# A change to a kernel

A Trainium2 kernel in raw Bass. Each change is traced through the code before it is run; then its result is given, and at the end why.

## The inputs

From the reference program:

~~~python
D_MODEL = 1024
BATCH = 1
SEQ = 256
DEPTH = 1
DEC_BATCH = 1
DEC_SEQ = 1024
PAST_LEN = 128
ATTN_HEADS = 8
ATTN_KV_HEADS = 2
HEAD_DIM = 64
ATTN_Q_WIDTH = ATTN_HEADS * HEAD_DIM
ATTN_KV_WIDTH = ATTN_KV_HEADS * HEAD_DIM
WINDOW = 128
ATTN_BLOCK = 128
NUM_BUCKETS = 32
MAX_DISTANCE = 128
GMLP_WIDTH = 512
GMLP_GROUPS = 4
GMLP_CHUNK = 128
SSD_INNER = 1024
SSD_HEAD_DIM = 64
SSD_HEADS = SSD_INNER // SSD_HEAD_DIM
SSD_GROUPS = 2
SSD_STATE = 128
SSD_CONV = 3
SSD_CHUNK = 128
SSD_XBC = SSD_INNER + 2 * SSD_GROUPS * SSD_STATE
N_DIR = 2
N_BRANCH = 3
FF_DIM = 4 * D_MODEL
EPS = 1e-6
NEG_INF = -1e30
IN_WIDTHS = (ATTN_Q_WIDTH, ATTN_KV_WIDTH, ATTN_KV_WIDTH, GMLP_WIDTH, GMLP_WIDTH,
             SSD_INNER, SSD_XBC, N_DIR * SSD_HEADS, N_BRANCH * D_MODEL)
IN_PROJ = sum(IN_WIDTHS)
kernel_name = 'hybrid_bidir_encoder'
~~~

The reference program's inputs, by name, type and shape:

~~~text
x_prompt: float32 [1, 256, 1024]
x_sample: float32 [1, 1024, 1024]
rel_bias: float32 [32, 8]
norm_mix_g: float32 [1, 1024]
w_in: float32 [1, 1024, 7456]
q_norm_g: float32 [1, 64]
k_norm_g: float32 [1, 64]
attn_sink: float32 [1, 8]
gmlp_ln_g: float32 [1, 512]
gmlp_ln_b: float32 [1, 512]
w_spatial: float32 [1, 4, 128, 128]
b_spatial: float32 [1, 4, 128]
conv_w: float32 [1, 3, 1536]
conv_b: float32 [1, 1536]
dt_bias: float32 [1, 2, 16]
a_log: float32 [1, 2, 16]
d_skip: float32 [1, 16]
ssd_norm_g: float32 [1, 1024]
w_up_attn: float32 [1, 512, 1024]
w_up_gmlp: float32 [1, 512, 1024]
w_up_ssd: float32 [1, 1024, 1024]
w_out: float32 [1, 1024, 1024]
norm_ff_g: float32 [1, 1024]
w_ff1: float32 [1, 1024, 4096]
w_ff2: float32 [1, 4096, 1024]
~~~

## The kernel

This version passes the check below. Parts that the changes do not touch are left out, as marked.

~~~python
from contextlib import ExitStack, contextmanager
import numpy as np
import concourse.bass as bass
from concourse import mybir
ALU = mybir.AluOpType
ACT = mybir.ActivationFunctionType
AX = mybir.AxisListType
F32 = mybir.dt.float32
F32R = mybir.dt.float32r
P = 128
D = 1024
SEQ_P, SEQ_S = 256, 1024
T = SEQ_P + SEQ_S
NT = T // P
KD = D // P
HEADS, HD = 8, 64
# ... lines 17 to 22 left out
_, C_K, _, _, _, C_Z, C_XBC, C_DT, C_GATE = np.cumsum(
# ... lines 24 to 35 left out
B_UP_AB = B_UP_C + KD
B_OUT = B_UP_AB + KD
B_FF = B_OUT + KD
N_TILES = B_FF + 2 * FF // P
GROUPS = ((0, 512), (512, 512), (1024, 256))
def shape_constants():
# ... lines 42 to 44 left out
    masks = np.stack([ident, le, le.T, ~le.T, ~le, np.ones((P, P)),
# ... lines 46 to 58 left out
    for c in range(NT):
        first, last = c in (0, SEQ_P // P), c in (SEQ_P // P - 1, NT - 1)
# ... lines 61 to 66 left out
IDENT, LE, GE, LT, GT, ONES, HALVES = range(7)
# ... lines 68 to 70 left out
    def sem(name):
        used.append(nc.alloc_semaphore(name=name))
        return used[-1]
# ... lines 74 to 76 left out
def build_layer(nc, a, scratch):
    with ExitStack() as ctx:
        lasting = ctx.enter_context(stage_semaphores(nc))
        with stage_semaphores(nc) as sem:
            consts = load_constants(nc, a, ctx.enter_context, sem)
        ws = WeightStream(ctx, nc, lasting, a["w_tiles"], consts["masks"])
        with ExitStack() as inner:
            xn = [inner.enter_context(nc.sbuf_tensor(n, [P, KD, T], F32R)) for n in ("xn_hi", "xn_lo")]
            with nc.sbuf_tensor("bias_sb", [P, HEADS, 3 * P], F32) as bias:
# ... lines 86 to 94 left out
def load_constants(nc, a, enter, sem):
    masks = enter(nc.sbuf_tensor("masks_sb", [P, 7, P], F32))
    norm_g = enter(nc.sbuf_tensor("norm_g_sb", [P, 2, KD], F32))
    eps = enter(nc.sbuf_tensor("eps_sb", [P, 1], F32))
    landed, eps_ok = sem("consts_landed"), sem("eps_ok")
    with nc.Block() as block:
        @block.sync
        def _(sp):
            sp.dma_start(masks[:], a["masks"]).then_inc(landed, 16)
            sp.dma_start(norm_g[:], a["norm_g"]).then_inc(landed, 16)
            sp.wait_ge(landed, 32)
        @block.vector
        def _(dve):
            dve.memset(eps[:], EPS).then_inc(eps_ok, 1)
            dve.wait_ge(eps_ok, 1)
    return {"masks": masks, "norm_g": norm_g, "eps": eps}
def three_products(pe, out, w_hi, w_lo, x_hi, x_lo, first, last):
    pe.matmul(out, w_hi, x_hi, start=first, stop=False)
    pe.matmul(out, w_lo, x_hi, start=False, stop=False)
    return pe.matmul(out, w_hi, x_lo, start=False, stop=last)
class WeightStream:
    def __init__(self, ctx, nc, sem, tiles, masks):
        def sb(what, dt=F32):
            return ctx.enter_context(nc.sbuf_tensor(f"w_{what}", [P, 2, KD, P], dt))
        self.raw, self.hi, self.lo = sb("raw"), sb("hi", F32R), sb("lo", F32R)
        self.tiles, self.masks = tiles, masks
        self.raw_in = [sem(f"w_raw_in{s}") for s in range(2)]
        self.hi_done, self.split_done = sem("w_hi_done"), sem("w_split_done")
    def load(self, sp, s, n):
        if not (isinstance(n, int) and n < 2):
            sp.wait_ge(self.split_done, n - 1)
        src = self.tiles[n] if isinstance(n, int) else self.tiles[bass.ds(n, 1)].rearrange("o p c -> p (o c)")
        sp.dma_start(self.raw[:, s].rearrange("p k f -> p (k f)"), src).then_inc(self.raw_in[s], 16)
    def split(self, pool, s, n):
        pool.wait_ge(self.raw_in[s], n * 8 + (16 - 8 * s))
        pool.tensor_tensor(self.hi[:, s], self.raw[:, s],
                           self.masks[:, ONES].unsqueeze(1).to_broadcast([P, KD, P]), ALU.mult).then_inc(self.hi_done, 1)
# ... lines 132 to 137 stand in the diff
        self.ones, self.eps, self.gain = consts["masks"][:, ONES], consts["eps"][:, 0:1], gain
        self.x, self.y_hi, self.y_lo, self.total, self.x_in, self.width = x, y_hi, y_lo, total, x_in, width
        self.means = KD // width
        squares = 0 if summed else 4
        self.summed_before = summed
        self.room = ctx.enter_context(nc.sbuf_tensor(f"{name}_room", [P, squares + self.means + self.Y, 512], F32))
        self.sq, self.root = self.room[:, 0:squares], self.room[:, squares:squares + self.means]
        self.y = self.room[:, squares + self.means:]
        (self.squared, self.paired, self.summed, self.logged, self.rooted, self.y_ready, self.hi_ready,
         self.lo_even, self.lo_odd) = (sem(f"{name}_{w}") for w in (
             "squared", "paired", "summed", "logged", "rooted", "y_ready", "hi_ready", "lo_even", "lo_odd"))
    def wait_for(self, engine, g):
        engine.wait_ge(self.lo_even, KD // 2 * (g + 1))
        engine.wait_ge(self.lo_odd, KD // 2 * (g + 1))
    def totals(self, g):
        return self.total[:, self.means * g:self.means * (g + 1), 0:GROUPS[g][1]]
    def scalar(self, act):
        def squares(g):
            t0, n = GROUPS[g]
            if self.x_in is not None:
                act.wait_ge(self.x_in[g], 16)
            for k in range(KD):
                at = g * KD + k
                if at >= 4:
                    act.wait_ge(self.summed, at // 2 - 1)
                act.activation(self.sq[:, at % 4, 0:n], self.x[:, k, t0:t0 + n], ACT.Square).then_inc(self.squared, 1)
        def halves(g):
            t0, n = GROUPS[g]
            r = self.root[:, :, 0:n]
            if not self.summed_before:
                act.wait_ge(self.summed, (g + 1) * KD // 2)
            act.activation(r, self.totals(g), ACT.Ln, scale=1.0 / (self.width * P), bias=self.eps).then_inc(self.logged, 1)
            act.wait_ge(self.logged, g + 1)
            act.activation(r, r, ACT.Exp, scale=-0.5).then_inc(self.rooted, 1)
            for k in range(KD):
                at = g * KD + k
                act.wait_ge(self.y_ready, at + 1)
                act.activation(self.y_hi[:, k, t0:t0 + n], self.y[:, at % self.Y, 0:n], ACT.Identity).then_inc(self.hi_ready, 1)
        if not self.summed_before:
            squares(0)
        for g in range(1, len(GROUPS)):
            if not self.summed_before:
                squares(g)
            halves(g - 1)
        halves(len(GROUPS) - 1)
    def tensor(self, pe):
        pairs = self.width // 2
        for g in range(len(GROUPS)):
            n = GROUPS[g][1]
            for i in range(KD // 2):
                at = g * KD // 2 + i
                pe.wait_ge(self.paired, at + 1)
                pe.matmul(self.totals(g)[:, i // pairs], self.ones, self.sq[:, 2 * (at % 2), 0:n],
                          start=i % pairs == 0, stop=i % pairs == pairs - 1).then_inc(self.summed, 1)
    def vector(self, dve):
        def add_pairs(g):
            n = GROUPS[g][1]
            for i in range(KD // 2):
                at = g * KD // 2 + i
                even = self.sq[:, 2 * (at % 2), 0:n]
                dve.wait_ge(self.squared, 2 * at + 2)
                dve.tensor_tensor(even, even, self.sq[:, 2 * (at % 2) + 1, 0:n], ALU.add).then_inc(self.paired, 1)
        def multiply(g):
            t0, n = GROUPS[g]
            dve.wait_ge(self.rooted, g + 1)
            for k in range(KD):
                at = g * KD + k
                if at >= self.Y:
                    last = at - self.Y
                    dve.wait_ge(self.lo_odd if last % 2 else self.lo_even, last // 2 + 1)
                dve.scalar_tensor_tensor(self.y[:, at % self.Y, 0:n], self.x[:, k, t0:t0 + n],
                                         self.gain[:, k:k + 1], self.root[:, k // self.width, 0:n],
                                         ALU.mult, ALU.mult).then_inc(self.y_ready, 1)
                if k % 2 and k > 1:
                    self.low_half(dve, g, k - 2, self.lo_odd)
            self.low_half(dve, g, KD - 1, self.lo_odd)
        if not self.summed_before:
            add_pairs(0)
        for g in range(1, len(GROUPS)):
            if not self.summed_before:
                add_pairs(g)
            multiply(g - 1)
        multiply(len(GROUPS) - 1)
    def gpsimd(self, pool):
        for g in range(len(GROUPS)):
            for k in range(0, KD, 2):
                self.low_half(pool, g, k, self.lo_even)
    def low_half(self, engine, g, k, done):
        t0, n = GROUPS[g]
        at = g * KD + k
        engine.wait_ge(self.hi_ready, at + 1)
        engine.tensor_tensor(self.y_lo[:, k, t0:t0 + n], self.y[:, at % self.Y, 0:n],
                             self.y_hi[:, k, t0:t0 + n].bitcast(F32), ALU.subtract).then_inc(done, 1)
def project(nc, a, scratch, consts, ws, xn, bias, sem):
    xn_hi, xn_lo = xn
    masks, norm_g = consts["masks"], consts["norm_g"]
    with ExitStack() as ctx:
        def sb(name, shape, dt=F32):
            return ctx.enter_context(nc.sbuf_tensor(name, shape, dt))
        x_T = sb("x_T_sb", [P, KD, T])
        result, squares, conv_raw = x_T[:, 0:2], x_T[:, 2:4], x_T[:, 4:6]
        v_tok = x_T[:, 6].rearrange("p (c d) -> p c d", c=NT)
        x_in = [sem(f"x_in{g}") for g in range(3)]
# ... lines 241 to 250 left out
        dt_T = sb("dt_T", [32, T])
        dt_b = sb("dt_b", [P, 32])
        a_row = sb("a_row", [P, 32])
        acc = ctx.enter_context(nc.psum_tensor("acc", [P, 3, 512], F32))
        aux = ctx.enter_context(nc.psum_tensor("aux", [P, 1536], F32))
        norm = Normalise(ctx, nc, consts, norm_g[:, 0], x_T, xn_hi, xn_lo,
# ... lines 257 to 262 left out
        squared = sem("qk_squared")
        summed = sem("qk_summed")
        scaled = sem("qk_step")
        rooted = sem("qk_rooted")
        ready = sem("result_ready")
        stored = [sem("stored0"), sem("stored1")]
# ... lines 269 to 283 left out
        with nc.Block() as block:
            @block.sync
            def _(sp):
# ... lines 287 to 324 left out
            def _(pool):
                for n in range(2):
                    ws.split(pool, n, n)
                norm.gpsimd(pool)
                pool.wait_ge(small_in, 16 * 5)
                pool.tensor_copy(dtw_hi[:], dtw[:]).then_inc(dtw_split, 1)
                pool.wait_ge(dtw_split, 1)
                pool.tensor_tensor(dtw_lo[:], dtw[:], dtw_hi[:].bitcast(F32), ALU.subtract).then_inc(dtw_split, 1)
                with pool.Fori(1, N_EARLY // 2) as pair:
                    f = pair * 2
                    for s in range(2):
                        pool.wait_ge(acc_full, f * 3 + 3 * (s - 1))
                        ws.split(pool, s, f + s)
                pool.wait_ge(acc_full, 3 * (N_EARLY - 1))
                ws.split(pool, 0, N_EARLY)
            @block.tensor
            def _(pe):
# ... lines 342 to 391 left out
            def _(act):
# ... lines 393 to 431 left out
            def _(dve):
# ... lines 433 to 437 left out
                def square(f):
# ... lines 439 to 482 left out
                with dve.Fori(0, N_XBC // 2) as pair:
                    j = pair * 2
                    for s in range(2):
# ... lines 486 to 489 left out
                        raw, out = conv_raw[:, s], result[:, s]
# ... lines 491 to 499 left out
class LateTiles:
    def __init__(self, ctx, nc, sem, name, ws, scratch, xn, first):
        def sb(what, shape):
            return ctx.enter_context(nc.sbuf_tensor(f"{name}_{what}", shape, F32))
        self.ws, self.result = ws, sb("result", [P, 2, T])
        self.acc = ctx.enter_context(nc.psum_tensor(f"{name}_acc", [P, 2, 512], F32))
        self.out = scratch["late_T"]
        self.xn, self.first = xn, first
        self.stored = [sem(f"{name}_stored{s}") for s in range(2)]
        self.full, self.read = (sem(f"{name}_{w}") for w in ("full", "read"))
# ... lines 510 to 519 left out
    def split(self, pool, s, m):
        if not (isinstance(m, int) and m < 2):
            pool.wait_ge(self.full, m * 3 - 3)
        self.ws.split(pool, s, m + (B_LATE + self.first))
    def product(self, pe, s, m, g, ks=range(KD)):
        t0, n = GROUPS[g]
# ... lines 526 to 536 left out
        t0, n = GROUPS[g]
# ... lines 538 to 541 left out
class RelativeBias:
    def __init__(self, ctx, nc, sem, a, scratch, bias, rows):
        def sb(name, shape):
            return ctx.enter_context(nc.sbuf_tensor(name, shape, F32))
        self.a, self.scratch, self.bias, self.rows = a, scratch, bias, rows
        self.onehot = sb("onehot_sb", [NBUCKET + 1, 512])
        self.table = sb("bias_table", [NBUCKET + 1, HEADS, P])
        self.rel_b = sb("rel_b", [NBUCKET + 1, HEADS])
        self.zeros = sb("zeros_sb", [P, P])
        self.summed = ctx.enter_context(nc.psum_tensor("ps_bias", [P, 2, 512], F32))
        (self.small_in, self.filled, self.rows_summed, self.rows_ok, self.rows_out, self.shifted_in, self.pads_out) = (
            sem("rb_" + n) for n in ("small_in", "filled", "rows_summed", "rows_ok", "rows_out", "shifted_in", "pads_out"))
# ... lines 554 to 575 left out
        for lo in (0, P + T):
# ... lines 577 to 588 left out
def attention_and_gmlp(nc, a, scratch, consts, ws, xn, bias, sem):
    masks = consts["masks"]
    W = 3 * P
    G, E = 4, 512
    with ExitStack() as ctx:
        def sb(name, shape):
            return ctx.enter_context(nc.sbuf_tensor(name, shape, F32))
# ... lines 596 to 625 left out
        (small_in, shifted, shift_ok, turned, summed, mean, sq, var, ginv, root, vn, mixed, scaled, gated) = (
            sem("g_" + n) for n in ("small_in", "shifted", "shift_ok", "turned", "summed", "mean", "sq", "var", "inv",
                                    "root", "vn", "mixed", "scaled", "gated"))
        def first(chunk, n=1):
            return isinstance(chunk, int) and chunk < n
        with nc.Block() as block:
# ... lines 632 to 684 left out
            def _(pool):
                late.split(pool, 1, 1)
                with pool.Fori(1, NT // 2 + 1) as pair:
                    for s in range(2):
                        late.split(pool, s, pair * 2 + s)
                late.split(pool, 0, NT + 2)
# ... lines 691 to 846 left out
            def _(act):
# ... lines 848 to 893 left out
def state_space(nc, a, scratch, consts, ws, xn, sem, backward):
    masks = consts["masks"]
    after, upto = (LT, GE) if backward else (GT, LE)
# ... lines 897 to 899 left out
    with ExitStack() as ctx:
        def sb(name, shape):
            return ctx.enter_context(nc.sbuf_tensor(tag + name, shape, F32))
# ... lines 903 to 915 left out
        cut_hi, cut_lo, after_r, dA_hi = (
            ctx.enter_context(nc.sbuf_tensor(tag + name, shape, F32R)) for name, shape in (
# ... lines 918 to 947 left out
        with nc.Block() as block:
            @block.sync
            def _(sp):
# ... lines 951 to 1000 left out
            def _(pe):
# ... lines 1002 to 1008 left out
                def step(s, n, came):
                    bT, cT = xbc[:, s, 8:10], xbc[:, s, 10:12]
                    very_first = isinstance(n, int) and n == 0
# ... lines 1012 to 1079 left out
            def _(act):
# ... lines 1081 to 1111 left out
            def _(pool):
# ... lines 1113 to 1144 left out
            def _(dve):
# ... lines 1146 to 1168 left out
                def step(s, n, stores, ahead):
# ... lines 1170 to 1187 left out
                    dve.tensor_tensor(state[:], kept[:], bank_b[:], ALU.add).then_inc(state_ready, 1)
                    if stores is not None and not backward:
# ... lines 1190 to 1194 left out
                    dve.tensor_tensor(heads(y[:, s]), heads(bank_a[:]), over_dims(decays[:, s, 1]), ALU.mult).then_inc(y_step, 1)
                    dve.wait_ge(y_step, n * 2 + 3)
                    dve.wait_ge(y_full, n + 1)
                    dve.tensor_tensor(y[:, s], y[:, s], bank_b[:], ALU.add).then_inc(y_step, 1)
                    dve.wait_ge(y_step, n * 2 + 4)
                    if backward:
                        dve.tensor_tensor(y[:, s], y[:, s], other[:, s], ALU.add).then_inc(y_ready, 1)
                    else:
                        dve.wait_ge(skip_ready, n + 1)
                        dve.tensor_tensor(y[:, s], y[:, s], skip[:], ALU.add).then_inc(y_out, 1)
# ... lines 1205 to 1207 left out
                with dve.Fori(0, NT // 2 - 2) as pair:
                    for s in range(2):
                        step(s, pair * 2 + (s + 2), pair * 16 + 16, pair * loads + (s + 2) * loads)
                step(0, NT - 2, 16 * (NT // 2 - 1), loads * NT // 2)
                step(1, NT - 1, 16 * (NT // 2 - 1), None)
                if backward:
                    gate(1, NT - 1)
def merge(nc, a, scratch, consts, ws, sem):
    masks = consts["masks"]
    with ExitStack() as ctx:
        def sb(name, shape, dt=F32):
            return ctx.enter_context(nc.sbuf_tensor(name, shape, dt))
        r_hi = sb("r_hi", [P, KD, T], F32R)
        r_lo = sb("r_lo", [P, KD, T], F32R)
        h = sb("h_T", [P, KD, T])
        with ExitStack() as inner:
            merged = inner.enter_context(nc.sbuf_tensor("merged", [P, KD, T], F32))
            y_ab_in = [sem(f"y_ab_in{k}") for k in range(KD)]
# ... lines 1226 to 1232 stand in the diff
        self.r_hi, self.r_lo, self.src, self.slot, self.came = r_hi, r_lo, src, slot, came
        self.high, self.low = sem(f"{name}_high"), sem(f"{name}_low")
    def wait_for(self, pe, k):
        pe.wait_ge(self.low, k + 1)
    def scalar(self, act):
        for k in range(KD):
            if self.came:
                act.wait_ge(self.came[k], 16)
            act.activation(self.r_hi[:, k], self.src[:, self.slot(k)], ACT.Identity).then_inc(self.high, 1)
    def vector(self, dve):
        for k in range(KD):
            dve.wait_ge(self.high, k + 1)
            dve.tensor_tensor(self.r_lo[:, k], self.src[:, self.slot(k)], self.r_hi[:, k].bitcast(F32), ALU.subtract).then_inc(self.low, 1)
def up_product(nc, a, scratch, ws, sem, r_hi, r_lo, merged, room, which, consts, y_ab_in):
    two = which == "ab"
    parts = 2 if two else 1
    with ExitStack() as ctx:
        first = B_UP_AB if two else B_UP_C
        gate = room[:, 0:2 * parts].rearrange("p (s b) t -> p s b t", s=2)
        if two:
            term = ctx.enter_context(nc.sbuf_tensor("terms", [P, parts, 512], F32))
        acc = ctx.enter_context(nc.psum_tensor(f"up_acc_{which}", [P, 6, 512], F32))
        gate_in = [sem(f"gate_in_{which}{s}") for s in range(2)]
        gate_ready = sem(f"gate_ready_{which}")
        full, read, added = sem(f"up_full_{which}"), sem(f"up_read_{which}"), sem(f"up_added_{which}")
        per_tile = 3 * parts
        ks = KD // parts
        def bank(tile, g, part):
            return g + 3 * (part if two else tile % 2)
        def y_ab_at(k):
            return (k + 2) % KD
        def load_y_ab(sp, k):
            sp.dma_start(room[:, y_ab_at(k)], scratch["y_T"][k]).then_inc(y_ab_in[k], 16)
        if two:
            split = Split(sem, "yab", r_hi, r_lo, room, y_ab_at, y_ab_in)
        else:
            ssd_g = ctx.enter_context(nc.sbuf_tensor("ssd_g", [P, KD], F32))
            y_in, g_in = [sem(f"y_c_in{g}") for g in range(len(GROUPS))], sem("ssd_g_in")
            norm = Normalise(ctx, nc, consts, ssd_g, room, r_hi, r_lo, acc, "yc", sem, y_in, width=KD // 2)
        with nc.Block() as block:
            @block.sync
            def _(sp):
                if two:
                    for k in (KD - 2, KD - 1):
                        load_y_ab(sp, k)
                else:
                    sp.dma_start(ssd_g[:], a["ssd_g"]).then_inc(g_in, 16)
                    for g, (t0, n) in enumerate(GROUPS):
                        sp.dma_start(room[:, :, t0:t0 + n], scratch["y_T"][8:16, :, t0:t0 + n].rearrange("j p t -> p j t")).then_inc(y_in[g], 16)
                for f in range(KD):
                    s = f % 2
                    ws.load(sp, s, first + f + 2)
                    if f == 0 and not two:
                        sp.wait_ge(norm.y_ready, KD * len(GROUPS))
# ... lines 1287 to 1289 left out
                    if f < 2 and two:
                        split.wait_for(sp, KD - 1)
# ... lines 1292 to 1296 left out
            @block.gpsimd
            def _(pool):
                if not two:
                    norm.gpsimd(pool)
                for m in range(1, KD + 1):
                    if m >= 2:
                        pool.wait_ge(full, per_tile * (m - 1))
                    ws.split(pool, m % 2, first + m)
            @block.tensor
            def _(pe):
                unit = 0
                if not two:
                    norm.tensor(pe)
                for f in range(KD):
                    pe.wait_ge(ws.split_done, first + f + 1)
                    for g, (t0, n) in enumerate(GROUPS):
                        for part in range(parts):
# ... lines 1314 to 1323 left out
                            mm.then_inc(full, 1)
                            unit += 1
            @block.scalar
            def _(act):
                if two:
                    split.scalar(act)
                else:
                    norm.scalar(act)
                for f in range(KD):
                    act.wait_ge(gate_in[f % 2], 16 * parts * (f // 2 + 1))
                    act.activation(gate[:, f % 2], gate[:, f % 2], ACT.Sigmoid).then_inc(gate_ready, 1)
            @block.vector
            def _(dve):
                unit = sums = 0
                if two:
                    split.vector(dve)
                else:
                    dve.wait_ge(g_in, 16)
                    norm.vector(dve)
                for f in range(KD):
                    dve.wait_ge(gate_ready, f + 1)
                    for g, (t0, n) in enumerate(GROUPS):
                        dst = merged[:, f, t0:t0 + n]
                        for part in range(parts):
                            dve.wait_ge(full, unit + 1)
                            if sums:
                                dve.wait_ge(added, sums)
                            out = term[:, part, 0:n] if two else dst
                            dve.tensor_tensor(out, acc[:, bank(f, g, part), 0:n], gate[:, f % 2, part, t0:t0 + n],
                                              ALU.mult).then_inc(read, 1)
                            unit += 1
                        if two:
                            for part in range(2):
                                dve.wait_ge(read, unit - 1 + part)
                                if part:
# ... lines 1359 to 1370 stand in the diff
        with nc.Block() as block:
            @block.sync
            def _(sp):
                for f in range(KD):
# ... lines 1375 to 1386 stand in the diff
                    pe.wait_ge(ws.split_done, B_OUT + f + 1)
                    for g, (t0, n) in enumerate(GROUPS):
                        if f >= 2:
                            pe.wait_ge(read, 3 * f + g - 5)
                        for k in range(KD):
                            if f == 0 and g == 0:
                                split.wait_for(pe, k)
# ... lines 1394 to 1408 stand in the diff
                    out = sq_sum[:, t0:t0 + n] if f == 0 else sq[:, u % 2, 0:n]
                    act.activation(out, h[:, f, t0:t0 + n], ACT.Square).then_inc(squared, 1)
            @block.vector
            def _(dve):
                def add_squares(u):
                    t0, n = GROUPS[u % 3]
                    dve.wait_ge(squared, u + 1)
                    if u >= 6:
                        dve.wait_ge(added, u - 5)
                    total = sq_sum[:, t0:t0 + n]
# ... lines 1419 to 1424 stand in the diff
                        hh = h[:, f, t0:t0 + n]
                        dve.tensor_tensor(hh, hh, acc[:, g + 3 * (f % 2), 0:n], ALU.add).then_inc(read, 1)
# ... lines 1427 to 1443 stand in the diff
            def _(sp):
                with sp.Fori(B_FF // 2 + 1, N_TILES // 2) as pair:
# ... lines 1446 to 1541 stand in the diff
}
def lay_out(inputs):
    i = {k: np.asarray(v) for k, v in inputs.items()}
    def tiles(w, cols):
        k, n = w.shape[0] // P, len(cols) // P
        return w[:, cols].reshape(k, P, n, P).transpose(2, 1, 0, 3).reshape(n, P, k * P)
    def by_partition(v):
        return v.reshape(-1, P).T
    w_in = i["w_in"][0]
# ... lines 1551 to 1555 left out
    all_cols = np.arange(D)
    ff1 = tiles(i["w_ff1"][0], np.arange(FF)).reshape(FF // 512, 4, P, KD * P)
    ff2 = i["w_ff2"][0].reshape(FF // 512, 4, P, 4, 2, P).transpose(0, 3, 2, 4, 1, 5).reshape(FF // 512, 4, P, KD * P)
    out = {
        "x_T": x.T.reshape(KD, P, T).transpose(1, 0, 2),
# ... lines 1561 to 1565 left out
        "norm_g": np.stack([by_partition(i["norm_mix_g"][0]), by_partition(i["norm_ff_g"][0])], 1),
        "qk_g": np.stack([np.concatenate([i[n][0]] * 2) for n in ("q_norm_g", "k_norm_g")], 1),
        "conv_wb": np.stack([by_partition(v) for v in (*i["conv_w"][0], i["conv_b"][0])], 1),
        "ssd_g": by_partition(i["ssd_norm_g"][0]),
# ... lines 1570 to 1574 left out
def kernel(**inputs):
# ... lines 1576 to 1585 left out
    scratch = {name: nc.dram_tensor("s_" + name, shape, F32).ap() for name, shape in _SCRATCH.items()}
# ... lines 1587 to 1591 left out
~~~

## The check

Each version is built for the chip and then run in the instruction-level simulator with its race detector on. The run must end, and the outputs must be finite and agree with the reference within bounds. A version can fail by a data race, a semaphore race, a deadlock, NaN or inf, wrong values, a read of memory that it has not written, or a refusal by the build. The simulator fills memory that was never written with NaN and refuses most reads of bytes that still belong to an earlier tile.

## Change 1, to the kernel above

~~~diff
--- before.py
+++ after.py
@@ -132,6 +132,13 @@
         pool.wait_ge(self.hi_done, n + 1)
         pool.tensor_tensor(self.lo[:, s], self.raw[:, s], self.hi[:, s].bitcast(F32),
                            ALU.subtract).then_inc(self.split_done, 1)
+    def high_half(self, act, s, n):
+        act.wait_ge(self.raw_in[s], n * 8 + (16 - 8 * s))
+        act.activation(self.hi[:, s], self.raw[:, s], ACT.Identity).then_inc(self.hi_done, 1)
+    def low_half(self, dve, s, n):
+        dve.wait_ge(self.hi_done, n + 1)
+        dve.tensor_tensor(self.lo[:, s], self.raw[:, s], self.hi[:, s].bitcast(F32),
+                          ALU.subtract).then_inc(self.split_done, 1)
 class Normalise:
     Y = 4
     def __init__(self, ctx, nc, consts, gain, x, y_hi, y_lo, total, name, sem, x_in=None, width=KD, summed=False):
@@ -1226,7 +1233,7 @@
             up_product(nc, a, scratch, ws, sem, r_hi, r_lo, merged, h, "c", consts, y_ab_in)
             up_product(nc, a, scratch, ws, sem, r_hi, r_lo, merged, h, "ab", consts, y_ab_in)
             acc = ctx.enter_context(nc.psum_tensor("acc6", [P, 6, 512], F32))
-            out_product(nc, a, ws, sem, r_hi, r_lo, merged, h, acc, masks)
+            out_product(nc, a, ws, sem, r_hi, r_lo, merged, h, acc)
         feed_forward(nc, a, ws, sem, r_hi, r_lo, h, acc, consts)
 class Split:
     def __init__(self, sem, name, r_hi, r_lo, src, slot=lambda k: k, came=None):
@@ -1359,12 +1366,12 @@
                                     dve.wait_ge(added, sums)
                                 dve.tensor_tensor(dst, dst, term[:, part, 0:n], ALU.add).then_inc(added, 1)
                                 sums += 1
-def out_product(nc, a, ws, sem, r_hi, r_lo, merged, h, acc, masks):
+def out_product(nc, a, ws, sem, r_hi, r_lo, merged, h, acc):
     with ExitStack() as ctx:
         sq_sum = ctx.enter_context(nc.sbuf_tensor("sq_sum", [P, T], F32))
         sq = ctx.enter_context(nc.sbuf_tensor("out_sq", [P, 2, 512], F32))
         full, read = sem("out_full"), sem("out_read")
-        squared, added, summed = sem("out_squared"), sem("out_added"), sem("out_summed")
+        squared, added = sem("out_squared"), sem("out_added")
         UNITS = KD * len(GROUPS)
         x_in = [sem(f"out_x_in{k}") for k in range(KD)]
         split = Split(sem, "merged", r_hi, r_lo, merged)
@@ -1375,12 +1382,6 @@
                     ws.load(sp, f % 2, B_OUT + f + 2)
                     for k in range(KD) if f == 0 else ():
                         sp.dma_start(h[:, k], a["x_T"][:, k]).then_inc(x_in[k], 16)
-            @block.gpsimd
-            def _(pool):
-                for m in range(1, KD + 1):
-                    if m >= 2:
-                        pool.wait_ge(full, 3 * (m - 1))
-                    ws.split(pool, m % 2, B_OUT + m)
             @block.tensor
             def _(pe):
                 for f in range(KD):
@@ -1394,15 +1395,16 @@
                             mm = three_products(pe, acc[:, g + 3 * (f % 2), 0:n], ws.hi[:, f % 2, k], ws.lo[:, f % 2, k],
                                                 r_hi[:, k, t0:t0 + n], r_lo[:, k, t0:t0 + n], k == 0, k == KD - 1)
                         mm.then_inc(full, 1)
-                for g, (t0, n) in enumerate(GROUPS):
-                    pe.wait_ge(added, UNITS - 5 + g)
-                    pe.matmul(acc[:, g, 0:n], masks[:, ONES], sq_sum[:, t0:t0 + n], start=True, stop=True).then_inc(summed, 1)
             @block.scalar
             def _(act):
                 split.scalar(act)
                 for u in range(UNITS):
                     f, g = u // 3, u % 3
                     t0, n = GROUPS[g]
+                    if g == 0:
+                        if f:
+                            act.wait_ge(full, 3 * f)
+                        ws.high_half(act, (f + 1) % 2, B_OUT + f + 1)
                     act.wait_ge(read, u + 1)
                     if u >= 5:
                         act.wait_ge(added, u - 4)
@@ -1419,6 +1421,7 @@
                     dve.tensor_tensor(total, total, sq[:, u % 2, 0:n], ALU.add).then_inc(added, 1)
                 split.vector(dve)
                 for f in range(KD):
+                    ws.low_half(dve, (f + 1) % 2, B_OUT + f + 1)
                     dve.wait_ge(x_in[f], 16)
                     for g, (t0, n) in enumerate(GROUPS):
                         dve.wait_ge(full, 3 * f + g + 1)
@@ -1427,17 +1430,22 @@
                         if 3 * f + g > 3:
                             add_squares(3 * f + g - 1)
                 add_squares(UNITS - 1)
+                dve.wait_ge(added, UNITS - 3)
 def feed_forward(nc, a, ws, sem, r_hi, r_lo, h, acc, consts):
     BLOCKS, KB = FF // 512, 4
     TILES = 8
     with ExitStack() as ctx:
         u_hi = ctx.enter_context(nc.sbuf_tensor("u_hi", [P, KB, T], F32R))
         u_lo = ctx.enter_context(nc.sbuf_tensor("u_lo", [P, KB, T], F32R))
+        sq_sum = ctx.enter_context(nc.sbuf_tensor("sq_sum_kept", [P, T], F32))
+        relu = ctx.enter_context(nc.sbuf_tensor("ff_relu", [P, 2, 512], F32))
+        square = ctx.enter_context(nc.sbuf_tensor("ff_square", [P, 2, 512], F32))
+        gain = consts["norm_g"][:, 1]
+        root = sq_sum
         acc1, acc2 = acc[:, 3:6], acc[:, 0:3]
-        full1, read1, squared, high, low = (sem("ff_" + n) for n in ("full1", "read1", "squared", "high", "low"))
-        full2, read2, stored = sem("ff_full2"), sem("ff_read2"), sem("ff_stored")
-        norm = Normalise(ctx, nc, consts, consts["norm_g"][:, 1], h, r_hi, r_lo, acc2, "hn", sem, summed=True)
-        relu, square = norm.room[:, 0:2], norm.room[:, 2:4]
+        full1, relued, squared, high, low = (sem("ff_" + n) for n in ("full1", "relued", "squared", "high", "low"))
+        full2, added, stored = sem("ff_full2"), sem("ff_added"), sem("ff_stored")
+        hn_hi, hn_lo, summed, logged, rooted = (sem("hn_" + n) for n in ("hi", "lo", "summed", "logged", "rooted"))
         U1, U2 = 3 * KB, 3 * KD
         with nc.Block() as block:
             @block.sync
@@ -1446,96 +1454,128 @@
                     for s in range(2):
                         ws.load(sp, s, pair * 2 + s)
                 for f in range(KD):
-                    sp.wait_ge(read2, 3 + (BLOCKS - 1) * U2 + 3 * f + 3)
+                    sp.wait_ge(added, 3 + (BLOCKS - 1) * U2 + 3 * f + 3)
                     sp.dma_start(a["out_T"][f], h[:, f]).then_inc(stored, 16)
                 sp.wait_ge(stored, 16 * KD)
-            @block.gpsimd
-            def _(pool):
-                def split_after(b, i):
-                    if i <= KB:
-                        pool.wait_ge(full1, b * U1 + 3 * i)
-                    else:
-                        pool.wait_ge(full2, b * U2 + 6 * (i - KB))
-                    ws.split(pool, (i + 1) % 2, b * TILES + (B_FF + i + 1))
-                norm.gpsimd(pool)
-                ws.split(pool, 1, B_FF + 1)
-                with pool.Fori(0, BLOCKS - 1) as b:
-                    for i in range(1, TILES + 1):
-                        split_after(b, i)
-                for i in range(1, TILES - 1):
-                    split_after(BLOCKS - 1, i)
+            def tile_done(engine, b, i):
+                if i < KB:
+                    engine.wait_ge(full1, b * U1 + 3 * (i + 1))
+                else:
+                    engine.wait_ge(full2, b * U2 + 6 * (i + 1 - KB))
             @block.tensor
             def _(pe):
-                pe.sem_inc(read1, 3)
-                pe.sem_inc(read2, 3)
-                with pe.Fori(0, BLOCKS) as b:
+                pe.sem_inc(relued, 3)
+                pe.sem_inc(added, 3)
+                def sums_of_squares():
+                    for g, (t0, n) in enumerate(GROUPS):
+                        mm = pe.matmul(acc2[:, g, 0:n], consts["masks"][:, ONES], sq_sum[:, t0:t0 + n], start=True, stop=True)
+                    mm.then_inc(summed, 1)
+                def block_of(b, very_first=False):
                     for i in range(KB):
                         s = i % 2
                         pe.wait_ge(ws.split_done, b * TILES + (B_FF + i + 1))
                         for g, (t0, n) in enumerate(GROUPS):
                             u = 3 * i + g
-                            pe.wait_ge(read1, b * U1 + (u + 1))
-                            if i == 0:
-                                norm.wait_for(pe, g)
+                            pe.wait_ge(relued, b * U1 + (u + 1))
                             for k in range(KD):
+                                if very_first and i == 0:
+                                    pe.wait_ge(hn_lo, KD * g + k + 1)
                                 mm = three_products(pe, acc1[:, g, 0:n], ws.hi[:, s, k], ws.lo[:, s, k],
                                                     r_hi[:, k, t0:t0 + n], r_lo[:, k, t0:t0 + n], k == 0, k == KD - 1)
                             mm.then_inc(full1, 1)
+                            if very_first and u == 0:
+                                sums_of_squares()
                     for i in range(KB):
                         s = i % 2
                         pe.wait_ge(ws.split_done, b * TILES + (B_FF + KB + i + 1))
                         for j in range(2):
                             for g, (t0, n) in enumerate(GROUPS):
                                 u = 6 * i + 3 * j + g
-                                pe.wait_ge(read2, b * U2 + (u + 1))
+                                if very_first and u < 3:
+                                    pe.wait_ge(logged, 3)
+                                pe.wait_ge(added, b * U2 + (u + 1))
                                 if i == 0 and j == 0:
-                                    pe.wait_ge(low, b * U1 + (2 + 3 * (KB - 1) + g + 1))
+                                    pe.wait_ge(low, b * U1 + (3 * (KB - 1) + g + 1))
                                 for k in range(KB):
                                     mm = three_products(pe, acc2[:, g, 0:n], ws.hi[:, s, KB * j + k], ws.lo[:, s, KB * j + k],
                                                         u_hi[:, k, t0:t0 + n], u_lo[:, k, t0:t0 + n], k == 0, k == KB - 1)
                                 mm.then_inc(full2, 1)
+                block_of(0, True)
+                with pe.Fori(1, BLOCKS) as b:
+                    block_of(b)
             @block.scalar
             def _(act):
-                norm.scalar(act)
-                norm.wait_for(act, len(GROUPS) - 1)
-                act.sem_inc(low, 2)
-                with act.Fori(0, BLOCKS) as b:
-                    def high_half(u):
+                def next_half(b, i):
+                    tile_done(act, b, i)
+                    ws.high_half(act, i % 2, b * TILES + (B_FF + i + 2))
+                for g, (t0, n) in enumerate(GROUPS):
+                    for k in range(KD):
+                        act.activation(r_hi[:, k, t0:t0 + n], h[:, k, t0:t0 + n], ACT.Identity, scale=gain[:, k:k + 1]).then_inc(hn_hi, 1)
+                        if g == 0 and k == KD - 1:
+                            ws.high_half(act, 1, B_FF + 1)
+                act.wait_ge(summed, 1)
+                for g, (t0, n) in enumerate(GROUPS):
+                    act.activation(root[:, t0:t0 + n], acc2[:, g, 0:n], ACT.Ln, scale=1.0 / D, bias=consts["eps"][:, 0:1]).then_inc(logged, 1)
+                act.wait_ge(logged, 3)
+                for g, (t0, n) in enumerate(GROUPS):
+                    act.activation(root[:, t0:t0 + n], root[:, t0:t0 + n], ACT.Exp, scale=-0.5).then_inc(rooted, 1)
+                def block_of(b, very_first=False, last=False):
+                    for u in range(U1):
                         i, g = u // 3, u % 3
                         t0, n = GROUPS[g]
-                        act.wait_ge(squared, b * U1 + (u + 1))
-                        act.activation(u_hi[:, i, t0:t0 + n], square[:, u % 2, 0:n], ACT.Identity).then_inc(high, 1)
-                    for u in range(U1):
-                        g = u % 3
-                        n = GROUPS[g][1]
-                        act.wait_ge(full1, b * U1 + (u + 1))
-                        act.wait_ge(low, b * U1 + (u + 1))
-                        act.activation(relu[:, u % 2, 0:n], acc1[:, g, 0:n], ACT.Relu).then_inc(read1, 1)
-                        if u:
-                            high_half(u - 1)
-                    high_half(U1 - 1)
+                        if g == 0 and i:
+                            next_half(b, i - 1)
+                        act.wait_ge(relued, b * U1 + (u + 4))
+                        act.activation(u_hi[:, i, t0:t0 + n], relu[:, u % 2, 0:n], ACT.Square).then_inc(high, 1)
+                        if not (very_first and u < 2):
+                            act.wait_ge(low, b * U1 + (u - 1))
+                        act.activation(square[:, u % 2, 0:n], relu[:, u % 2, 0:n], ACT.Square).then_inc(squared, 1)
+                    for i in range(KB - 1, TILES - 2 if last else TILES):
+                        next_half(b, i)
+                block_of(0, True)
+                with act.Fori(1, BLOCKS - 1) as b:
+                    block_of(b)
+                block_of(BLOCKS - 1, False, True)
             @block.vector
             def _(dve):
-                norm.vector(dve)
-                with dve.Fori(0, BLOCKS) as b:
-                    def low_half(u):
+                def next_half(b, i):
+                    ws.low_half(dve, i % 2, b * TILES + (B_FF + i + 2))
+                for g, (t0, n) in enumerate(GROUPS):
+                    for k in range(KD):
+                        dve.wait_ge(hn_hi, KD * g + k + 1)
+                        dve.scalar_tensor_tensor(r_lo[:, k, t0:t0 + n], h[:, k, t0:t0 + n], gain[:, k:k + 1],
+                                                 r_hi[:, k, t0:t0 + n].bitcast(F32), ALU.mult, ALU.subtract).then_inc(hn_lo, 1)
+                    if g == 0:
+                        ws.low_half(dve, 1, B_FF + 1)
+                dve.wait_ge(rooted, 3)
+                def block_of(b, very_first=False, last=False):
+                    for u in range(U1):
                         i, g = u // 3, u % 3
                         t0, n = GROUPS[g]
-                        dve.wait_ge(high, b * U1 + (u + 1))
+                        if g == 0 and i:
+                            next_half(b, i - 1)
+                        dve.wait_ge(full1, b * U1 + (u + 1))
+                        if not (very_first and u < 2):
+                            dve.wait_ge(squared, b * U1 + (u - 1))
+                        dve.scalar_tensor_tensor(relu[:, u % 2, 0:n], acc1[:, g, 0:n], 0.0, root[:, t0:t0 + n],
+                                                 ALU.max, ALU.mult).then_inc(relued, 1)
+                        dve.wait_ge(squared, b * U1 + (u + 1))
                         dve.tensor_tensor(u_lo[:, i, t0:t0 + n], square[:, u % 2, 0:n], u_hi[:, i, t0:t0 + n].bitcast(F32),
                                           ALU.subtract).then_inc(low, 1)
-                    for u in range(U1):
-                        n = GROUPS[u % 3][1]
-                        dve.wait_ge(read1, b * U1 + (u + 4))
-                        r = relu[:, u % 2, 0:n]
-                        dve.tensor_tensor(square[:, u % 2, 0:n], r, r, ALU.mult).then_inc(squared, 1)
-                        low_half(u)
                     for u in range(U2):
                         f, g = u // 3, u % 3
                         t0, n = GROUPS[g]
+                        if u % 6 == 0 and not (last and u // 6 == 3):
+                            next_half(b, KB - 1 + u // 6)
                         hh = h[:, f, t0:t0 + n]
                         dve.wait_ge(full2, b * U2 + (u + 1))
-                        dve.tensor_tensor(hh, hh, acc2[:, g, 0:n], ALU.add).then_inc(read2, 1)
+                        dve.tensor_tensor(hh, hh, acc2[:, g, 0:n], ALU.add).then_inc(added, 1)
+                    if not last:
+                        next_half(b, TILES - 1)
+                block_of(0, True)
+                with dve.Fori(1, BLOCKS - 1) as b:
+                    block_of(b)
+                block_of(BLOCKS - 1, False, True)
 _SCRATCH = {
     "qk_T": (5, P, TPAD), "v_tok": (TPAD, P), "uv_T": (N_UV, P, T), "xbc_T": (N_XBC, P, T),
     "late_T": (N_LATE, P, T), "dt": (NT, P, 2, 32), "bias_rows": (P, HEADS * 512), "y_T": (16, P, T), "y_tok": (NT, P, SH * SHD),
~~~

### Trace

1. The diff, hunk by hunk.
- `WeightStream` gains `high_half` (ScalarE) and `low_half` (VectorE): `raw`, `hi`, `lo`, `raw_in`, `hi_done`, `split_done`.
- `merge` and `out_product` drop `masks` and the semaphore `out_summed`.
- `out_product`: the GpSimd split block and the ones-matmul over `sq_sum` go; ACT and DVE take the split; DVE ends on `dve.wait_ge(added, UNITS - 3)`.
- `feed_forward`: new tensors `sq_sum_kept` [P, T], `ff_relu`, `ff_square`; `Normalise` goes; new semaphores `relued`, `added`, `hn_*`; the GpSimd block goes; PE gains `sums_of_squares` into `acc2` (banks 0 to 2); ACT and DVE scale `h` by `gain`, apply `root` at the relu, and split the weights; the first and last block are peeled out of `Fori`.

2. Who writes `sq_sum` in `out_product`? ACT writes `out = sq_sum[:, t0:t0 + n] if f == 0`, for u = 0, 1, 2; DVE adds into it with `dve.tensor_tensor(total, total, sq[:, u % 2, 0:n], ALU.add)` for u = 3 to 23, 21 increments of `added`. The new final wait is 24 − 3 = 21, which matches. This tensor is `nc.sbuf_tensor("sq_sum", [P, T], F32)`, entered in the `ExitStack` of `out_product`, so it is freed when that function returns. Its only reader on PE, the ones-matmul, has been removed.

3. Who writes `sq_sum_kept` before its first read? `feed_forward` allocates `sq_sum = ctx.enter_context(nc.sbuf_tensor("sq_sum_kept", [P, T], F32))` and sets `root = sq_sum`. It is a different tensor from the one in step 2; the signature `feed_forward(nc, a, ws, sem, r_hi, r_lo, h, acc, consts)` passes nothing in. Its accesses in order:
- PE, `block_of(0, True)`, after unit u = 0: `pe.matmul(acc2[:, g, 0:n], consts["masks"][:, ONES], sq_sum[:, t0:t0 + n], ...)`, a read of columns 0:512, 512:1024, 1024:1280; the last increments `summed`.
- ACT: `act.wait_ge(summed, 1)`, then the `Ln` writes `root[:, t0:t0 + n]`.

The first write waits for the first read. No DMA, memset or copy fills it earlier.

4. Do the addresses coincide? Counting per-partition bytes above `h`, with allocation in stack order: `merged` takes 8 × 1280 × 4 = 40960 bytes, and `sq_sum` follows at +40960. In `feed_forward`, `u_hi` and `u_lo` take 4 × 1280 × 4 = 20480 each, 40960 together, so `sq_sum_kept` also lands at +40960. The name "kept" relies on that overlap: the bytes hold the right sums, but they were written under `sq_sum`. The simulator refuses most reads of bytes that still belong to an earlier tile. Were the placement different, the bytes would be another tensor's or unwritten, and the read would be just as invalid. The matmul for g = 0 reads memory that `sq_sum_kept` never wrote.

5. Can anything stop earlier, in the new split of `out_product`? With B_OUT even (slot `f % 2` for tile `B_OUT + f`):
- f = 0: ACT runs `high_half(act, 1, B_OUT + 1)` with no wait on `full`. Slot 1 last held tile B_OUT − 1, read by PE in the previous block, which has ended.
- f = 1: `act.wait_ge(full, 3)`, then slot 0 gets tile B_OUT + 2; PE's three units on tile B_OUT are complete.
- f = 7: `full` ≥ 21, slot 0 gets B_OUT + 8 = B_FF, as the removed loop did with m = 8 and 3 × 7 = 21.

The removed block's waits were `full`, `raw_in` and `hi_done`; all three reappear. DVE's write of `lo[:, s]` waits `hi_done` ≥ n + 1, which for f ≥ 1 ACT raises only after its wait on `full`. The overwrite of `raw[:, s]` waits `split_done` ≥ n − 1, raised by the `low_half` that follows both reads of `raw`.

6. A cycle in `out_product`? DVE at f = 1 waits `hi_done` for tile B_OUT + 2. ACT issues it at u = 3, after units 0 to 2, which need `read` ≥ 3, given by DVE at f = 0. At f = 2, ACT must pass u = 5, needing `read` ≥ 6 and `added` ≥ 1; DVE gives `add_squares(3)` at unit 4 and `add_squares(4)` at unit 5, both within f = 1. At f = 7, ACT unit 20 needs `added` ≥ 16, which is `add_squares(18)`, issued at unit 19 in f = 6. The load of tile B_OUT + f + 2 needs only the split of B_OUT + f. No cycle.

7. Legality and space. ACT writing F32R through `Identity` from SBUF is a ScalarE SBUF write of a 4-byte dtype; `scale=gain[:, k:k + 1]` is a per-partition pointer, which the Trainium skill's "ScalarE: Activation LUTs" lists as allowed. The relu instruction has one PSUM tensor input (`acc1`) and one SBUF input (`root`), inside the limit of one PSUM input. Each matmul output is at most 512 columns. Space: old room 5 × 2048 = 10240 bytes; new 5120 + 4096 + 4096 = 13312, the same as `sq_sum` plus `out_sq` (5120 + 4096) and 4096 more. The total cannot be formed from the printed lines.

8. Is the bad read reached? PE unit 0 needs `split_done` ≥ B_FF + 1 (step 5, f = 7), `relued` ≥ 1 (pre-incremented by 3) and `hn_lo` ≥ 1 to 8. ACT's eight activations for g = 0 have no wait; DVE follows each through `hn_hi`. All are met, so `sums_of_squares` issues directly after the first unit of block 0.

9. Later places, briefly.
- `acc2` reuse: `pe.wait_ge(logged, 3)` covers the `Ln` reads before the first second-layer matmul.
- `u_lo` at unit u waits `squared` ≥ u + 1; ACT writes `u_hi` before `square` on its FIFO queue, but DVE waits on the later instruction's semaphore only, and `high` is never waited on. That is a possible race report, after the read in step 4.
- `relu[:, u % 2]` rewrite waits `squared` ≥ u − 1, unit u − 2's last read; `square` rewrite waits `low` ≥ u − 1.
- `low`: no pre-increment now; PE waits 9 + g + 1 = 10, 11, 12, the units i = 3.
- Tile counts: per block ACT splits i = 0 to 7; the last block stops at i = 5, tile B_FF + 63. DVE in the last block does i = 0, 1, 2, then 3, 4, 5 at u = 0, 6, 12. These agree.
- `u_hi` rewrite in block b + 1 follows `next_half(b, 7)`, which waits `full2` ≥ 24(b + 1).
- Values: relu(r·z) = r·relu(z) for r > 0, so moving `root` after the product is sound.

10. Weighing. The read of `sq_sum_kept` by the ones-matmul is certain on every schedule and precedes any write under that name (steps 3, 4, 8). The split in `out_product`, which comes earlier, closes on its waits. The unwaited `high` is possible and later. The forecast is a refused read of bytes that still belong to `sq_sum`.

Verdict before the run: it reads memory that it has not written, or goes out of bounds (chance of passing: 7 in 100).

### Result

The version read memory that it had not written, or went out of bounds.

~~~text
RuntimeError: Attempt to read data for sbuf tensor sq_sum_kept (id: 111) accessed memory that's potentially conflicting with
  - sq_sum (line 1371, 
~~~

## Trying a fix

Steps 3 and 4 found this fault: the message names `sq_sum_kept` as the tensor read and `sq_sum` as the conflicting owner, and is cut after "line 1371,". One allocation spanning both functions would repair it. Near the SBUF limit, a kept buffer shared with the `yc` room avoids raising the peak.

~~~diff
--- before.py
+++ after.py
@@ -148,5 +148,8 @@
         squares = 0 if summed else 4
         self.summed_before = summed
-        self.room = ctx.enter_context(nc.sbuf_tensor(f"{name}_room", [P, squares + self.means + self.Y, 512], F32))
+        if "spare" in consts:
+            self.room = consts["spare"]
+        else:
+            self.room = ctx.enter_context(nc.sbuf_tensor(f"{name}_room", [P, squares + self.means + self.Y, 512], F32))
         self.sq, self.root = self.room[:, 0:squares], self.room[:, squares:squares + self.means]
         self.y = self.room[:, squares + self.means:]
@@ -1228,4 +1231,7 @@
         r_lo = sb("r_lo", [P, KD, T], F32R)
         h = sb("h_T", [P, KD, T])
+        spare = sb("merge_spare", [P, 6 + Normalise.Y, 512])
+        sq_sum = spare[:, 0:3].rearrange("p s t -> p (s t)")[:, 0:T]
+        consts = dict(consts, spare=spare, sq_sum=sq_sum)
         with ExitStack() as inner:
             merged = inner.enter_context(nc.sbuf_tensor("merged", [P, KD, T], F32))
@@ -1234,5 +1240,5 @@
             up_product(nc, a, scratch, ws, sem, r_hi, r_lo, merged, h, "ab", consts, y_ab_in)
             acc = ctx.enter_context(nc.psum_tensor("acc6", [P, 6, 512], F32))
-            out_product(nc, a, ws, sem, r_hi, r_lo, merged, h, acc)
+            out_product(nc, a, ws, sem, r_hi, r_lo, merged, h, acc, consts)
         feed_forward(nc, a, ws, sem, r_hi, r_lo, h, acc, consts)
 class Split:
@@ -1258,5 +1264,5 @@
         gate = room[:, 0:2 * parts].rearrange("p (s b) t -> p s b t", s=2)
         if two:
-            term = ctx.enter_context(nc.sbuf_tensor("terms", [P, parts, 512], F32))
+            term = consts["spare"][:, 0:parts]
         acc = ctx.enter_context(nc.psum_tensor(f"up_acc_{which}", [P, 6, 512], F32))
         gate_in = [sem(f"gate_in_{which}{s}") for s in range(2)]
@@ -1367,8 +1373,7 @@
                                 dve.tensor_tensor(dst, dst, term[:, part, 0:n], ALU.add).then_inc(added, 1)
                                 sums += 1
-def out_product(nc, a, ws, sem, r_hi, r_lo, merged, h, acc):
+def out_product(nc, a, ws, sem, r_hi, r_lo, merged, h, acc, consts):
     with ExitStack() as ctx:
-        sq_sum = ctx.enter_context(nc.sbuf_tensor("sq_sum", [P, T], F32))
-        sq = ctx.enter_context(nc.sbuf_tensor("out_sq", [P, 2, 512], F32))
+        sq_sum, sq = consts["sq_sum"], consts["spare"][:, 3:5]
         full, read = sem("out_full"), sem("out_read")
         squared, added = sem("out_squared"), sem("out_added")
@@ -1438,7 +1443,6 @@
         u_hi = ctx.enter_context(nc.sbuf_tensor("u_hi", [P, KB, T], F32R))
         u_lo = ctx.enter_context(nc.sbuf_tensor("u_lo", [P, KB, T], F32R))
-        sq_sum = ctx.enter_context(nc.sbuf_tensor("sq_sum_kept", [P, T], F32))
-        relu = ctx.enter_context(nc.sbuf_tensor("ff_relu", [P, 2, 512], F32))
-        square = ctx.enter_context(nc.sbuf_tensor("ff_square", [P, 2, 512], F32))
+        sq_sum = consts["sq_sum"]
+        relu, square = consts["spare"][:, 5:7], consts["spare"][:, 7:9]
         gain = consts["norm_g"][:, 1]
         root = sq_sum
~~~

`sq_sum` keeps its owner from its writes to the ones-matmul. The spare buffer takes 20480 bytes per partition, exactly the old `yc` room, and `terms`, `sq`, `relu` and `square` are views of it, so the peak stays. Its views overlap only across blocks. The remaining risks are slicing the rearranged view, and the unwaited `high`, which the first fault may have hidden; in-order completion on ScalarE likely covers it. Chance of passing: 80 in 100.

The patched version passed the check.

The run confirms that one allocation held from writer to reader removes the refused read; the patched version was not run on a chip. The patch cures the fault, adds no wait and keeps the new split and late scaling. It gives up separate allocations: the `yc` room, `terms`, `sq_sum`, `sq`, `relu` and `square` now share one buffer held through `merge`. "Near the SBUF limit" rests partly on left-out lines. The moves of `terms`, `sq`, `relu` and `square` were not tested alone.

## Why change 1 failed

The deciding rule is the check's: the simulator refuses most reads of bytes that still belong to an earlier tile, this matmul's read among them. Before the change, `out_product` ran the ones-matmul itself, behind `pe.wait_ge(added, UNITS - 5 + g)`, while its tensor was alive.

If the overlap is exact, as step 4's count suggests, a chip would likely read the right sums (not run), and the patch then changes who owns the bytes and not the sums; neither the code nor a skill page fixes the placement.

The trace in hindsight. The forecast was right, and steps 3, 4 and 8 decided it. Step 4's count of 40960 bytes on both sides recounts correctly; it assumed allocation in stack order, and the message confirms an overlap, though not that it is exact. Step 5 took B_OUT as even, a value that rests on left-out constants. Step 1 says that the first and last block are peeled out of `Fori`; that holds for ACT and DVE, while PE peels only the first and runs the rest in `pe.Fori(1, BLOCKS)`. The second concern, in step 9, was the `high` semaphore with no wait on it. The patched version leaves those lines alone and passed, so the check did not report it with `squared` as cover for `u_hi`; that pass settles nothing about the chip.

To carry over. When a change moves the reader of an SBUF tensor into a later function, check that the allocation that was written stays alive until that read is done and is the one passed in, or that its data are copied into the new tensor first. A new tensor of the same shape at the same likely address has no writer under its own name, and the simulator refuses most reads of it.
